# A change to a kernel

A Trainium2 kernel in Tile. Each change is traced through the code before it is run; then its result is given, and at the end why.

## The inputs

From the reference program:

~~~python
D_MODEL = 2048
BATCH = 1
SEQ = 256
DEPTH = 2
MEM_LEN = 256
N_HEADS = 12
MIX_WIDTH = 3 * D_MODEL // 4
HEAD_DIM = MIX_WIDTH // N_HEADS
DIFF_QK_DIM = HEAD_DIM // 2
N_KV_HEADS = 4
GQA_GROUP = N_HEADS // N_KV_HEADS
KV_WIDTH = N_KV_HEADS * HEAD_DIM
WINDOW = 128
BLOCK = 128
N_MEM_HEADS = 4
MEM_WIDTH = D_MODEL - MIX_WIDTH
MEM_HEAD_DIM = MEM_WIDTH // N_MEM_HEADS
D_FF = 4 * D_MODEL
N_BUCKETS = 32
MAX_DISTANCE = 128
RMS_EPS = 1e-6
NEG_INF = -1e30
N_LAYERS_A = (DEPTH + 1) // 2
N_LAYERS_B = DEPTH // 2
IN_A = 3 * MIX_WIDTH + MEM_WIDTH
IN_B = MIX_WIDTH + 2 * KV_WIDTH + MEM_WIDTH
kernel_name = "hybrid_diffattn_swa_sink_memxattn_encoder"
_drawn_inputs = setup_inputs
def setup_inputs(seed: int = 0) -> dict:
    key = jax.random.key(seed)
    ks = jax.random.split(key, 26)
    f32 = jnp.float32
    def w(k, shape, fan_in):
        return jax.random.normal(k, shape, f32) * fan_in ** -0.5
    def gain(k, shape):
        return 1.0 + 0.05 * jax.random.normal(k, shape, f32)
    x = jax.random.normal(ks[0], (BATCH, SEQ, D_MODEL), f32)
    mem = jax.random.normal(ks[1], (BATCH, MEM_LEN, D_MODEL), f32)
    offset = jax.random.randint(ks[2], (BATCH, 1), 0, 1024, dtype=jnp.int32)
    positions = offset + jnp.arange(SEQ, dtype=jnp.int32)[None, :]
    return {
        "x": x,
        "mem": mem,
        "positions": positions,
        "rel_bias": 0.5 * jax.random.normal(ks[3], (N_BUCKETS, N_HEADS), f32),
        "norm_attn": gain(ks[4], (DEPTH, D_MODEL)),
        "norm_mem": gain(ks[5], (DEPTH, D_MODEL)),
        "norm_mlp": gain(ks[6], (DEPTH, D_MODEL)),
        "w_in_a": w(ks[7], (N_LAYERS_A, D_MODEL, IN_A), D_MODEL),
        "a_q_norm": gain(ks[8], (N_LAYERS_A, DIFF_QK_DIM)),
        "a_k_norm": gain(ks[9], (N_LAYERS_A, DIFF_QK_DIM)),
        "a_lambda_q1": 0.1 * jax.random.normal(ks[10], (N_LAYERS_A, DIFF_QK_DIM), f32),
        "a_lambda_k1": 0.1 * jax.random.normal(ks[11], (N_LAYERS_A, DIFF_QK_DIM), f32),
        "a_lambda_q2": 0.1 * jax.random.normal(ks[12], (N_LAYERS_A, DIFF_QK_DIM), f32),
        "a_lambda_k2": 0.1 * jax.random.normal(ks[13], (N_LAYERS_A, DIFF_QK_DIM), f32),
        "a_subln": gain(ks[14], (N_LAYERS_A, HEAD_DIM)),
        "w_in_b": w(ks[15], (N_LAYERS_B, D_MODEL, IN_B), D_MODEL),
        "b_q_norm": gain(ks[16], (N_LAYERS_B, HEAD_DIM)),
        "b_k_norm": gain(ks[17], (N_LAYERS_B, HEAD_DIM)),
        "b_sink": 0.5 * jax.random.normal(ks[18], (N_LAYERS_B, N_HEADS), f32),
        "w_mem_kv": w(ks[19], (DEPTH, D_MODEL, 2 * MEM_WIDTH), D_MODEL),
        "m_q_norm": gain(ks[20], (DEPTH, MEM_HEAD_DIM)),
        "m_k_norm": gain(ks[21], (DEPTH, MEM_HEAD_DIM)),
        "w_out": w(ks[22], (DEPTH, MIX_WIDTH + MEM_WIDTH, D_MODEL), MIX_WIDTH + MEM_WIDTH),
        "w_up": w(ks[23], (DEPTH, D_MODEL, D_FF), D_MODEL),
        "w_down": w(ks[24], (DEPTH, D_FF, D_MODEL), D_FF),
    }
def setup_inputs(seed=0):
    import zlib
    import numpy as np
    out = dict(_drawn_inputs(seed))
    spreads = {}
    factors = {'norm_mem': 8.0,
     'a_lambda_q1': 8.0,
     'b_q_norm': 8.0,
     'b_k_norm': 8.0,
     'b_sink': 8.0,
     'm_q_norm': 8.0,
     'm_k_norm': 8.0,
     'a_lambda_q2': 3.134}
    for name, (base, spread) in spreads.items():
        noise = np.random.default_rng([zlib.crc32(name.encode()), seed]).standard_normal(out[name].shape)
        drawn = base * np.exp(spread * noise) if base else spread * noise
        out[name] = __import__('jax').numpy.asarray(drawn.astype(out[name].dtype))
    for name, factor in factors.items():
        out[name] = (out[name] * factor).astype(out[name].dtype)
    return out
~~~

## The kernel

This version passes the check below.

~~~python
import math
from collections import deque
from contextlib import ExitStack
import numpy as np
import concourse.bacc as bacc
import concourse.bass as bass
import concourse.tile as tile
from concourse import mybir
from concourse._compat import with_exitstack
from concourse.bass_utils import run_bass_kernel_spmd
from concourse.masks import make_identity
F32 = mybir.dt.float32
F32R = mybir.dt.float32r
BF16 = mybir.dt.bfloat16
I32 = mybir.dt.int32
AF = mybir.ActivationFunctionType
ALU = mybir.AluOpType
AX = mybir.AxisListType
P = 128
S = 256
D = 2048
KT = D // P
FF = 4 * D
EPS = 1e-6
NEG = -1e30
LOWEST = -3.0e38
GAP = 3
DIFF_AT = {5: 4, 4: 6}
BW = 14
OUT_FAST = ((5,), (4, 5))
WAIT = 2
MEM_AT = 3
MEM_GAP = 3
ROWS_AT = 6
PREP_AT = 9
BGAP = 4
SCORED = 4
RES_AT = 8
RES_GAP = 1
SQ_WAIT = 3
SINGLE = 4
AHEAD = 2
WARM = 10
FAST = (1, 3, 5, 7, 9, 11, 13, 15, 17, 19, 21, 23, 25, 27, 29)
LATE = (3, 5, 7, 9, 11, 13, 15, 17, 19, 21, 23, 25, 27)
AWAY = range(6, 12)
LATE_BLK = (9, 13, 17, 21, 25)
LOOK = 2
KEEP_AFTER = (2, 6)
MADE_GAP = 1
MADE = (3, 9, 15, 21, 27)
MADE_LATE = (7, 13, 19, 25)
LAM_INIT = 0.8 - 0.6 * math.exp(-0.3 * 0)
G_ATTN, G_MEM, G_MLP = 0, 2 * KT, 4 * KT
G_AQ, G_AK, G_BQ, G_BK = 96, 97, 98, 99
G_MQ, G_MK, G_SUB = 100, 102, 104
NG = 105
R_SINK = 256
R_POS = 268
NR = 524
@with_exitstack
def trunk(ctx: ExitStack, tc: tile.TileContext, xin, xtok, memin, memtok, posrel, gcol, rows,
          w_a, w_b, w_mem, w_out, w_up, w_down, out):
    nc = tc.nc
    cp = ctx.enter_context(tc.tile_pool(name="cp", bufs=1))
    wp = ctx.enter_context(tc.tile_pool(name="wp", bufs=4))
    xp = ctx.enter_context(tc.tile_pool(name="xp", bufs=1))
    tp = ctx.enter_context(tc.tile_pool(name="tp", bufs=1))
    pp = ctx.enter_context(tc.tile_pool(name="pp", bufs=4, space=bass.MemoryType.PSUM))
    dp = ctx.enter_context(tc.tile_pool(name="dp", bufs=1, space=bass.MemoryType.DRAM))
    uid = [0]
    def nm(s):
        uid[0] += 1
        return f"{s}{uid[0]}"
    def bank(tag="aux"):
        return pp.tile([P, 512], F32, tag=tag, name=nm(tag))
    def quad(tag, shape=(P, 2, 2, 256), dt=F32R):
        return xp.tile(list(shape), dt, tag=tag, name=nm(tag), bufs={"x2": 8, "h2": 6, "blk": 10}[tag])
    class Halves:
        def __init__(self, tag_of=lambda pair: "x2"):
            self.tag_of = tag_of
            self.pairs = {}
        def __getitem__(self, k):
            return self.pairs[k // 2][:, k % 2]
        def new(self, k):
            if k // 2 not in self.pairs:
                self.pairs[k // 2] = quad(self.tag_of(k // 2))
            return self[k]
    def blk(shape, dt):
        return quad("blk", shape, dt)
    def big(shape):
        return xp.tile(shape, F32, tag="big", name=nm("big"), bufs=1)
    def t2k(shape, dt=F32):
        return tp.tile(shape, dt, tag="t2k", name=nm("t2k"), bufs=6)
    def t1k():
        return tp.tile([P, 256], F32, tag="t1k", name=nm("t1k"), bufs=4)
    def small(n):
        return tp.tile([P, n], F32, tag="sm", name=nm("sm"), bufs=36)
    def as32(t):
        return t.bitcast(F32)
    gc = cp.tile([P, NG], F32, name="gc")
    nc.scalar.dma_start(gc[:, 0:KT], gcol[:, 0:KT])
    xt = cp.tile([P, 2, D], F32, name="xt")
    nc.scalar.preload_act_table_set("natural_log_exp_and_others")
    ident = cp.tile([P, P], F32, name="ident")
    make_identity(nc, ident)
    ones = cp.tile([P, P], F32, name="ones")
    nc.vector.memset(ones, 1.0)
    warm = bank()
    for _ in range(WARM):
        nc.tensor.matmul(warm[:, 0:P], lhsT=ones, rhs=ones, start=True, stop=True)
    r2 = cp.tile([P, 2], F32, name="r2")
    ssq = cp.tile([P, 2, 4], F32, name="ssq")
    gs = cp.tile([P, 5], F32, name="gs")
    neglam = cp.tile([P, 1], F32, name="neglam")
    rw = cp.tile([P, NR], F32, name="rw")
    def inv_sqrt(dst, src, n):
        y = small(n)
        nc.scalar.activation(y, src, AF.Ln)
        nc.scalar.activation(y, y, AF.Exp, scale=-0.5)
        e = small(n)
        nc.vector.tensor_tensor(e, y, y, op=ALU.mult)
        nc.vector.scalar_tensor_tensor(e, e, -0.5, src, op0=ALU.mult, op1=ALU.mult)
        nc.vector.scalar_tensor_tensor(dst, e, 1.5, y, op0=ALU.add, op1=ALU.mult)
    tasks = []
    clock = [0]
    scored = [0]
    class Stage:
        def __init__(self, f, gap, after=None, light=False):
            self.f = f
            self.gap = gap
            self.after = after
            self.light = light
        def __call__(self):
            self.f()
    def Scores(f):
        s = Stage(f, None)
        s.room = lambda: scored[0] < SCORED
        return s
    def Light(f, gap):
        return Stage(f, gap, gap, True)
    class Task:
        def __init__(self, stages, after=(), wait=0, gap=GAP, front=False):
            self.stages = deque(stages)
            self.after = list(after)
            self.gap = gap
            self.ready = clock[0] + wait
            tasks.insert(0 if front else len(tasks), self)
        def can(self):
            return all(not t.stages for t in self.after)
        def light(self):
            return getattr(self.stages[0], "light", False)
        def room(self):
            return getattr(self.stages[0], "room", lambda: True)()
        def step(self):
            done = self.stages.popleft()
            done()
            gap = getattr(done, "after", None)
            if gap is None:
                gap = getattr(self.stages[0], "gap", None) if self.stages else None
                gap = self.gap if gap is None else gap
            self.ready = clock[0] + gap
            if not self.stages:
                tasks.remove(self)
    def tick(n=1):
        clock[0] += 1
        for t in [t for t in tasks if t.light()]:
            if t.ready <= clock[0] and t.can():
                t.step()
        for _ in range(n):
            for t in tasks:
                if t.ready <= clock[0] and t.can() and t.room():
                    t.step()
                    break
    def flush(only=None):
        def left():
            return tasks if only is None else [t for t in only if t.stages]
        while left():
            t = left()[0]
            while not t.can():
                t = next(a for a in t.after if a.stages)
            t.step()
    weights = {"a": w_a, "b": w_b, "mem0": w_mem[0], "mem1": w_mem[1], "out0": w_out[0], "out1": w_out[1],
               "up0": w_up[0], "up1": w_up[1], "down0": w_down[0], "down1": w_down[1]}
    plan = deque()
    def plan_chunks(name, chunks):
        plan.extend((name, c, j) for c in chunks for j in range(8))
    def fast_pairs(name, h):
        if name.startswith("out"):
            return OUT_FAST[h]
        if name.startswith("down"):
            return LATE if (name, h) == ("down0", 1) else FAST
        return ()
    def made_pairs(name, h):
        if name.startswith("down"):
            return MADE_LATE if (name, h) == ("down0", 1) else MADE
        return ()
    def plan_pairs(name, n):
        plan.extend((name, h, j) for h in range(2) for j in range(2 * n))
    for layer, (name, chunks) in enumerate((("a", (6, 0, 3, 7, 1, 4, 8, 2, 5, 9)), ("b", (3, 4, 0, 1, 2, 5)))):
        plan_chunks(name, chunks)
        plan_chunks(f"mem{layer}", range(2))
        plan_pairs(f"out{layer}", 8)
        plan_chunks(f"up{layer}", range(16))
        plan_pairs(f"down{layer}", 32)
    ready = deque()
    behind = [None]
    done = [None]
    sums = {}
    slots = deque()
    def raw_quad(name, shape, taken=None):
        if name.startswith("out"):
            return quad("blk", shape, F32)
        taken.append(slots.popleft())
        t = taken[-1].rearrange("p k s -> p (k s)")
        return t.rearrange("p (a n) -> p a n", a=2) if len(shape) == 3 else t
    def sums_tag(key):
        if key[0] == "down0" and key[1] == 1:
            return "blk" if key[2] in LATE_BLK else "x2"
        return "blk" if key[0].startswith("out") else "x2"
    def first_sum(a, first, upper):
        nc.vector.tensor_tensor(a, first.rearrange("p (a n) -> p a n", a=2), upper.unsqueeze(1).broadcast_to([P, 2, 512]), op=ALU.add)
    def make_sum(name, h, j):
        box = {}
        def load(i):
            if i == 0:
                box["raw"] = quad("h2", (P, 1024), F32), t2k([P, 512])
            first, upper = box["raw"]
            with tc.issue_after(behind[0].ins):
                if i < 2:
                    nc.sync.dma_start(first[:, i * 512:(i + 1) * 512], weights[name][h, 2 * j][:, i * 512:(i + 1) * 512])
                else:
                    nc.sync.dma_start(upper, weights[name][h, 2 * j + 1][:, 512:1024])
        def add():
            first, upper = box["raw"]
            box["a"] = quad("h2", (P, 2, 512), F32)
            box["kept"] = dp.tile([P, 2, 512], F32, name=nm("madesum"))
            first_sum(box["a"], first, upper)
            made_in[name, h, j] = box["kept"]
            save(0)
        def save(i):
            nc.gpsimd.dma_start(box["kept"][:, i, :], box["a"][:, i, :])
        return Task([lambda: load(0), lambda: load(1), lambda: load(2), add, lambda: save(1)], gap=MADE_GAP)
    made_in = {}
    hidden_in, hids = {}, {}
    loaded = {}
    def load_pair(name, c, p, early=False):
        key = (name, c, p)
        if key in loaded or p not in fast_pairs(name, c) or early and len(slots) < 4:
            return
        src = weights[name][c]
        taken = []
        first = raw_quad(name, (P, 1024), taken)
        nc.sync.dma_start(first, src[2 * p])
        if key in made_in:
            a = raw_quad(name, (P, 2, 512), taken)
            nc.sync.dma_start(a, made_in[key])
            raw = t2k([P, 512])
            nc.sync.dma_start(raw, src[2 * p + 1][:, 0:512])
        else:
            a = None
            raw = raw_quad(name, (P, 1024), taken)
            nc.sync.dma_start(raw, src[2 * p + 1])
        loaded[key] = first, raw, a, taken
    def sum_pair(name, c, p):
        key = (name, c, p)
        first, raw, a, taken = loaded.pop(key)
        if a is None:
            a = raw_quad(name, (P, 2, 512), taken)
            first_sum(a, first, raw[:, 512:1024])
        b = raw_quad(name, (P, 2, 512), taken)
        nc.vector.tensor_tensor(b[:, 0, :], a[:, 1, :], first[:, 0:512], op=ALU.add)
        nc.vector.tensor_tensor(b[:, 1, :], b[:, 0, :], raw[:, 0:512], op=ALU.add)
        ah, al, bh, bl = [quad(sums_tag(key), (P, 2, 512)) for _ in range(4)]
        split(ah, al, a)
        split(bh, bl, b)
        sums[key] = (ah, al, bh, bl)
        slots.extend(taken)
    def load_hidden(k):
        if k in hidden_in and k not in hids:
            hids[k] = t2k([P, 512])
            nc.sync.dma_start(hids[k], hidden_in[k])
    def fetch(parts=1, lead=None):
        name, c, j = plan.popleft()
        src = weights[name][c, j]
        p = j // 2
        seven_ = p in fast_pairs(name, c)
        down = name.startswith("down")
        if seven_:
            load_pair(name, c, p)
            raw = loaded[name, c, p][j % 2]
        else:
            raw = wp.tile([P, 1024], F32, tag="raw", name=nm("raw"))
        if down and j % 2 == 0:
            load_hidden(p)
            for i in range(1, LOOK + 1):
                load_pair(name, c, p + i, True)
            load_hidden(p + 1)
        hi = wp.tile([P, 1024], F32R, tag="hi", name=nm("hi"))
        lo = wp.tile([P, 1024], F32R, tag="lo", name=nm("lo"))
        n = 1024 // parts
        if seven_:
            with tc.issue_after(done[0].ins):
                if j % 2 == 1:
                    split(hi[:, 0:512], lo[:, 0:512], raw[:, 0:512])
                    sum_pair(name, c, p)
                else:
                    split(hi, lo, raw)
        else:
            for i in range(parts):
                s = slice(i * n, (i + 1) * n)
                if lead is not None:
                    lead(i)
                behind[0] = nc.sync.dma_start(raw[:, s], src[:, s])
                done[0] = split(hi[:, s], lo[:, s], raw[:, s])
        ready.append(((name, c, j), hi, lo))
    def piece(name, c, j, lead=None):
        if lead is not None:
            fetch(2, lead)
            if j == 7:
                for _ in range(AHEAD):
                    fetch()
        else:
            while plan and len(ready) <= AHEAD:
                fetch()
        key, hi, lo = ready.popleft()
        assert key == (name, c, j), (key, name, c, j)
        return hi, lo
    def split_gain(hi, lo, src, g):
        nc.scalar.activation(hi, src, AF.Copy, scale=g)
        nc.vector.scalar_tensor_tensor(lo, src, g, as32(hi), op0=ALU.mult, op1=ALU.subtract)
    def split(hi, lo, src):
        nc.scalar.copy(hi, src)
        return nc.vector.tensor_tensor(lo, src, as32(hi), op=ALU.subtract)
    def make_x2(X2, k, src, g):
        t = X2.new(k)
        split_gain(t[:, 0, :], t[:, 1, :], src, g)
    def chunk_sq(c):
        for t in range(2):
            junk = t2k([P, 512])
            nc.scalar.activation(junk, xt[:, t, c * 512:(c + 1) * 512], AF.Square, accum_out=ssq[:, t, c:c + 1])
    def mean_sq():
        e1 = small(2)
        nc.vector.tensor_reduce(e1, ssq, axis=AX.X, op=ALU.add)
        nc.vector.tensor_scalar(e1, e1, 1.0 / D, EPS, op0=ALU.mult, op1=ALU.add)
        return e1
    def row_stats(st):
        e1 = mean_sq()
        nc.vector.tensor_scalar_mul(st[:, 0:2], e1, EPS)
        inv_sqrt(st[:, 2:4], e1, 2)
    def mlp_stats():
        nc.vector.reciprocal(r2, mean_sq())
    def to_features(c, X2, gain, tag):
        def two(i):
            pt = bank(tag)
            for dd in range(2):
                d = 4 * c + 2 * i + dd
                for t in range(2):
                    nc.tensor.transpose(out=pt[:, dd * S + t * P:dd * S + (t + 1) * P], in_=xt[:, t, d * P:(d + 1) * P], identity=ident)
            for dd in range(2):
                d = 4 * c + 2 * i + dd
                make_x2(X2, d, pt[:, dd * S:(dd + 1) * S], gc[:, gain + d:gain + d + 1])
        return Task([lambda: two(0), lambda: two(1)], wait=1, gap=1)
    def chunk_tok(w, c, X2, before=None, lead=None, steps=1):
        ps = [bank("mm") for _ in range(2)]
        for j in range(8):
            if before is not None:
                before(j)
            hi, lo = piece(w, c, j, lead and (lambda i: lead(2 * j + i)))
            for kk in range(2):
                for t in range(2):
                    k = 2 * j + kk
                    ws = slice(kk * 512, kk * 512 + 512)
                    xh = X2[k][:, 0, t * P:(t + 1) * P]
                    xl = X2[k][:, 1, t * P:(t + 1) * P]
                    nc.tensor.matmul(ps[t], lhsT=xh, rhs=hi[:, ws], start=(k == 0), stop=False)
                    nc.tensor.matmul(ps[t], lhsT=xh, rhs=lo[:, ws], start=False, stop=False)
                    nc.tensor.matmul(ps[t], lhsT=xl, rhs=hi[:, ws], start=False, stop=(k == KT - 1))
            tick(steps)
        return ps
    def chunk_out(w, c, nj, x2_of, tag, steps=1):
        ps = [bank(tag) for _ in range(4)]
        def cols(kk, o):
            return slice(kk * 512 + o * P, kk * 512 + (o + 1) * P)
        def hi_mm(o, k, hi, x2):
            nc.tensor.matmul(ps[o], lhsT=hi[:, cols(k % 2, o)], rhs=x2.rearrange("p a s -> p (a s)"),
                             start=(k == 0), stop=(k == 2 * nj - 1))
        def lo_mm(o, k, lo, x2):
            nc.tensor.matmul(ps[o][:, 256:512], lhsT=lo[:, cols(k % 2, o)], rhs=x2[:, 0, :], start=False, stop=False)
        for j in range(0, nj, 2):
            two = [piece(w, c, j + i) for i in range(2)]
            x2 = [x2_of(2 * j + i) for i in range(4)]
            if j == 0:
                for o in range(4):
                    hi_mm(o, 0, two[0][0], x2[0])
            for kk in range(4):
                for o in range(4):
                    lo_mm(o, 2 * j + kk, two[kk // 2][1], x2[kk])
            for kk in range(1 if j == 0 else 0, 4):
                for o in range(4):
                    hi_mm(o, 2 * j + kk, two[kk // 2][0], x2[kk])
            for _ in range(2):
                tick(steps)
        return ps
    LOWER, UPPER = slice(0, 512), slice(512, 1024)
    def three(acc_, first_, last_, x, w2, ws):
        nc.tensor.matmul(acc_, lhsT=x(0), rhs=w2[0][:, ws], start=first_, stop=False)
        nc.tensor.matmul(acc_, lhsT=x(0), rhs=w2[1][:, ws], start=False, stop=False)
        nc.tensor.matmul(acc_, lhsT=x(1), rhs=w2[0][:, ws], start=False, stop=last_)
    def one_of_eight(own, n, t, k, k_last, two, at):
        three(own[n][t], k == 0, k == k_last, lambda part: at(k % 2, t, part), two[(k + n) % 2], UPPER if n else LOWER)
    def differences(t2, h):
        v = t2k([P, 512])
        h4 = h.rearrange("p (a s) -> p a s", a=4)
        nc.vector.tensor_tensor(v[:, 0:256].rearrange("p (a s) -> p a s", a=2), h4[:, 0:4:3, :],
                                h4[:, 1:2, :].broadcast_to([P, 2, P]), op=ALU.subtract)
        nc.vector.tensor_tensor(v[:, 256:384], h[:, 384:512], v[:, 0:128], op=ALU.add)
        nc.vector.tensor_tensor(v[:, 384:512], h[:, 256:384], v[:, 256:384], op=ALU.subtract)
        split(t2[:, 0, :], t2[:, 1, :], v)
    def seven(own, side, first_, last_, two, sums2, at, t2):
        ah, al, bh, bl = [v.rearrange("p a n -> p (a n)") for v in sums2]
        def d(i):
            return lambda part: t2[:, part, i * P:(i + 1) * P]
        three(side[0], first_, last_, lambda part: at(0, 0, part), two[0], LOWER)
        three(own[0][0], False, False, lambda part: at(1, 0, part), two[1], LOWER)
        three(own[1][0], False, False, d(3), two[0], UPPER)
        three(side[1], first_, last_, d(0), (ah, al), UPPER)
        three(side[3], first_, last_, d(1), (ah, al), LOWER)
        three(side[2], first_, last_, d(2), (bh, bl), LOWER)
        three(own[0][1], False, False, lambda part: at(1, 1, part), (bh, bl), UPPER)
    def shared(side, add_to):
        q1, u2, u3, u4, u5 = [t2k([P, 512]) for _ in range(5)]
        nc.scalar.copy(q1, side[0])
        nc.vector.tensor_tensor(u2, side[2], q1, op=ALU.subtract)
        nc.vector.tensor_tensor(u4, side[1], u2, op=ALU.subtract)
        nc.vector.tensor_tensor(u3, u2, side[3], op=ALU.subtract)
        nc.vector.tensor_tensor(u5, u3, side[1], op=ALU.subtract)
        add_to(0, 0, q1)
        add_to(0, 1, u4)
        add_to(1, 0, u3)
        add_to(1, 1, u5)
    def norm_T(ps, st, nseg, g, later=False):
        dim = 512 // nseg
        qn = []
        hi = blk([P, 4, S], F32R)
        lo = blk([P, 4, S], F32R)
        def rows():
            ms = small(2 * nseg)
            rs = small(2 * nseg)
            for t in range(2):
                sq = t2k([P, 512])
                nc.scalar.activation(sq, ps[t], AF.Square)
                m = ms[:, t * nseg:(t + 1) * nseg]
                nc.vector.tensor_reduce(m, sq.rearrange("p (n d) -> p n d", d=dim), axis=AX.X, op=ALU.add)
                nc.vector.tensor_scalar(m, m, 1.0 / dim, st[:, t:t + 1], op0=ALU.mult, op1=ALU.add)
            inv_sqrt(rs, ms, 2 * nseg)
            for t in range(2):
                q = t2k([P, 512])
                nc.vector.tensor_tensor(q.rearrange("p (n d) -> p n d", d=dim), ps[t].rearrange("p (n d) -> p n d", d=dim),
                                        rs[:, t * nseg:(t + 1) * nseg].unsqueeze(2).broadcast_to([P, nseg, dim]), op=ALU.mult)
                qn.append(q)
        def tr():
            for t in range(2):
                pt = bank()
                for h in range(4):
                    nc.tensor.transpose(out=pt[:, h * P:(h + 1) * P], in_=qn[t][:, h * P:(h + 1) * P], identity=ident)
                ts = slice(t * P, (t + 1) * P)
                split_gain(hi[:, :, ts], lo[:, :, ts], pt.rearrange("p (h s) -> p h s", s=P), g)
        if not later:
            rows()
        return (hi, lo), Task([rows, tr][not later:], wait=WAIT, gap=WAIT)
    def val_f32(v, ps, st):
        for t in range(2):
            nc.scalar.activation(v[:, t, :], ps[t], AF.Copy, scale=st[:, 2 + t:3 + t])
    def val_split(ps, st):
        hi = blk([P, 2, 512], F32R)
        lo = blk([P, 2, 512], F32R)
        for t in range(2):
            split_gain(hi[:, t, :], lo[:, t, :], ps[t], st[:, 2 + t:3 + t])
        return hi, lo
    def transpose_p(p_of):
        pt = bank()
        for kt in range(2):
            for qt in range(2):
                nc.tensor.transpose(out=pt[:, kt * S + qt * P:kt * S + (qt + 1) * P], in_=p_of(qt)[:, kt * P:(kt + 1) * P], identity=ident)
        return pt
    def diff_head(hl, qT, kT, v, bias, H2, hg):
        box = {}
        def scores():
            scored[0] += 1
            box["s"] = []
            m = small(4)
            nm_ = small(4)
            sm = small(4)
            ps = [bank(), bank()]
            for qt in range(2):
                qs = slice(qt * P, (qt + 1) * P)
                for a, b in ((0, 0), (0, 1), (1, 0)):
                    for c in range(2):
                        r = slice(c * 64, c * 64 + 64)
                        nc.tensor.matmul(ps[c][:, qt * S:(qt + 1) * S], lhsT=qT[a][r, hl, qs], rhs=kT[b][r, hl, :],
                                         start=(a + b == 0), stop=(a == 1))
            for qt in range(2):
                s = t2k([P, 2, S])
                for c in range(2):
                    i = c * 2 + qt
                    nc.vector.tensor_tensor_reduce(s[:, c, :], ps[c][:, qt * S:(qt + 1) * S], bias[:, hg, qt, :], 1.0, LOWEST,
                                                   ALU.add, ALU.max, m[:, i:i + 1])
                    nc.vector.tensor_scalar_mul(nm_[:, i:i + 1], m[:, i:i + 1], -1.0)
                    nc.scalar.activation(s[:, c, :], s[:, c, :], AF.Exp, bias=nm_[:, i:i + 1], scale=1.0, accum_out=sm[:, i:i + 1])
                box["s"].append(s)
            box["sm"] = sm
        def weigh():
            sm = box["sm"]
            rec = small(2)
            nc.vector.reciprocal(rec, sm[:, 2:4])
            rho = small(2)
            nc.vector.scalar_tensor_tensor(rho, sm[:, 0:2], neglam[:, 0:1], rec, op0=ALU.mult, op1=ALU.mult)
            for qt in range(2):
                s = box["s"][qt]
                nc.vector.scalar_tensor_tensor(s[:, 0, :], s[:, 1, :], rho[:, qt:qt + 1], s[:, 0, :], op0=ALU.mult, op1=ALU.add)
        def values():
            scored[0] -= 1
            pt = transpose_p(lambda qt: box["s"][qt][:, 0, :])
            aT = t2k([P, 512])
            nc.scalar.copy(aT, pt)
            box["aT"] = aT
        def mix():
            sm = box["sm"]
            aT = box["aT"]
            po = bank()
            ss = small(2)
            for qt in range(2):
                o = po[:, qt * P:(qt + 1) * P]
                for kt in range(2):
                    nc.tensor.matmul(o, lhsT=aT[:, kt * S + qt * P:kt * S + (qt + 1) * P], rhs=v[:, kt, hl * P:(hl + 1) * P],
                                     start=(kt == 0), stop=(kt == 1))
            for qt in range(2):
                junk = t1k()
                nc.scalar.activation(junk[:, 0:P], po[:, qt * P:(qt + 1) * P], AF.Square, accum_out=ss[:, qt:qt + 1])
            s2 = small(2)
            nc.vector.scalar_tensor_tensor(s2, sm[:, 0:2], EPS, sm[:, 0:2], op0=ALU.mult, op1=ALU.mult)
            nc.vector.scalar_tensor_tensor(ss, ss, 1.0 / P, s2, op0=ALU.mult, op1=ALU.add)
            rs = small(2)
            inv_sqrt(rs, ss, 2)
            on = t1k()
            nc.vector.tensor_tensor(on.rearrange("p (a e) -> p a e", e=P), po[:, 0:S].rearrange("p (a e) -> p a e", e=P),
                                    rs.unsqueeze(2).broadcast_to([P, 2, P]), op=ALU.mult)
            box["on"] = on
        def finish():
            pt = bank()
            for qt in range(2):
                nc.tensor.transpose(out=pt[:, qt * P:(qt + 1) * P], in_=box["on"][:, qt * P:(qt + 1) * P], identity=ident)
            make_x2(H2, hg, pt[:, 0:S], gs[:, 4:5])
        return Scores(scores), Light(weigh, 3), values, mix, finish
    def plain_head(hl, kl, qT, kT, v, bias, sink, H2, hg):
        box = {}
        def scores():
            ps = bank()
            for qt in range(2):
                qs = slice(qt * P, (qt + 1) * P)
                o = ps[:, qt * S:(qt + 1) * S]
                nc.tensor.matmul(o, lhsT=qT[0][:, hl, qs], rhs=kT[0][:, kl, :], start=True, stop=False)
                nc.tensor.matmul(o, lhsT=qT[0][:, hl, qs], rhs=kT[1][:, kl, :], start=False, stop=False)
                nc.tensor.matmul(o, lhsT=qT[1][:, hl, qs], rhs=kT[0][:, kl, :], start=False, stop=True)
            s = t2k([P, 2, S])
            nmx = small(2)
            sm = small(2)
            if bias is not None:
                m = small(2)
                for qt in range(2):
                    nc.vector.tensor_tensor_reduce(s[:, qt, :], ps[:, qt * S:(qt + 1) * S], bias[:, hg, qt, :], 1.0, LOWEST,
                                                   ALU.add, ALU.max, m[:, qt:qt + 1])
                nc.vector.tensor_scalar(nmx, m, sink, -1.0, op0=ALU.max, op1=ALU.mult)
                src = s
            else:
                src = ps.rearrange("p (a k) -> p a k", k=S)
                nc.vector.tensor_reduce(nmx, src, axis=AX.X, op=ALU.max, negate=True)
            for qt in range(2):
                nc.scalar.activation(s[:, qt, :], src[:, qt, :], AF.Exp, bias=nmx[:, qt:qt + 1], scale=1.0, accum_out=sm[:, qt:qt + 1])
            if sink is not None:
                es = small(2)
                nc.scalar.activation(es, nmx, AF.Exp, bias=sink, scale=1.0)
                nc.vector.tensor_tensor(sm, sm, es, op=ALU.add)
            rec = small(2)
            nc.vector.reciprocal(rec, sm)
            for qt in range(2):
                nc.vector.tensor_scalar_mul(s[:, qt, :], s[:, qt, :], rec[:, qt:qt + 1])
            box["s"] = s
        def values():
            pt = transpose_p(lambda qt: box["s"][:, qt, :])
            ah = t2k([P, 512], F32R)
            al = t2k([P, 512], F32R)
            split(ah, al, pt)
            box["a"] = (ah, al)
        def finish():
            ah, al = box["a"]
            po = bank()
            o = po[:, 0:S]
            es = slice(kl * P, (kl + 1) * P)
            for kt in range(2):
                ks = slice(kt * S, (kt + 1) * S)
                nc.tensor.matmul(o, lhsT=v[0][:, kt, es], rhs=ah[:, ks], start=(kt == 0), stop=False)
                nc.tensor.matmul(o, lhsT=v[0][:, kt, es], rhs=al[:, ks], start=False, stop=False)
                nc.tensor.matmul(o, lhsT=v[1][:, kt, es], rhs=ah[:, ks], start=False, stop=(kt == 1))
            t = H2.new(hg)
            split(t[:, 0, :], t[:, 1, :], o)
        return scores, values, finish
    bkt = dp.tile([4, 64 * S], BF16, name="bkt")
    bsv = dp.tile([P, 12 * 2 * S], F32, name="bsv")
    tabs = {}
    def bias_distance():
        pr = cp.tile([P, 50], F32, name="posrel")
        with tc.issue_after(behind[0].ins):
            nc.sync.dma_start(pr, posrel)
        tabs["pr"] = pr
        pk, pq = pr[:, 0:2].bitcast(I32), rw[:, R_POS:R_POS + S].bitcast(I32)
        tabs["d"] = t2k([P, 2, S], I32)
        for t in range(2):
            nc.gpsimd.tensor_tensor(tabs["d"][:, t, :], pk[:, t:t + 1].broadcast_to([P, S]), pq, op=ALU.subtract)
    def bias_float():
        tabs["f"] = t2k([P, 2, S])
        with tc.issue_after(done[0].ins):
            nc.vector.tensor_copy(tabs["f"], tabs["d"])
    def bias_size():
        f, n, b = tabs["f"], t2k([P, 2, S]), t2k([P, 2, S])
        nc.vector.scalar_tensor_tensor(n, f, -1.0, f, op0=ALU.mult, op1=ALU.max)
        nc.vector.tensor_scalar_min(b, n, 8.0)
        tabs["n"], tabs["b"] = n, b
    def bias_steps(*at):
        for thr in at:
            nc.vector.scalar_tensor_tensor(tabs["b"], tabs["n"], float(thr), tabs["b"], op0=ALU.is_ge, op1=ALU.add)
    def bias_side():
        f = tabs["f"]
        nc.vector.tensor_scalar(f, f, 0.0, 16.0, op0=ALU.is_gt, op1=ALU.mult)
        bb = t1k().bitcast(BF16).rearrange("p (t k) -> p t k", k=S)
        nc.vector.tensor_tensor(bb, tabs["b"], f, op=ALU.add)
        nc.sync.dma_start(bkt.rearrange("(t g) (r k) -> (g r) t k", t=2, k=S), bb)
    def bias_table():
        tab = tabs["pr"][:, 2:50]
        parts = []
        for i in range(3):
            part = cp.tile([P, 48], BF16, name=f"tab{i}")
            nc.vector.tensor_copy(part, tab)
            if i < 2:
                nc.vector.tensor_tensor(tab, tab, part, op=ALU.subtract)
            parts.append(part)
        it = t1k()[:, 0:P].bitcast(I32)
        nc.gpsimd.iota(it.rearrange("p (b g) -> p b g", g=4), pattern=[[1, 32], [0, 4]], base=0, channel_multiplier=0)
        fl = t1k()[:, 0:P]
        nc.vector.tensor_copy(fl, it)
        itf = cp.tile([P, 1], F32, name="itf")
        nc.vector.tensor_tensor_reduce(fl, fl, ident, 1.0, 0.0, ALU.mult, ALU.add, itf)
        tabs["parts"], tabs["iota"] = parts, itf
    def bias_hot(i):
        oh = blk([P, 8, S], BF16)
        hot = oh.rearrange("p r q -> p (r q)")
        for g in range(4):
            nc.gpsimd.dma_start(hot[g::4, :], bkt[g:g + 1, i * 2048:(i + 1) * 2048].broadcast_to([32, 2048]))
        nc.vector.tensor_scalar(hot, hot, tabs["iota"][:, 0:1], None, op0=ALU.is_equal)
        tabs[i] = oh
    def bias_rows(i, bias):
        oh = tabs[i]
        for qt in range(2):
            ps = bank()
            for r in range(8):
                for n, part in enumerate(tabs["parts"]):
                    nc.tensor.matmul(ps[:, r * 48:(r + 1) * 48], lhsT=oh[:, r, qt * P:(qt + 1) * P], rhs=part, start=(n == 0), stop=(n == 2))
            (nc.scalar.copy if qt else nc.vector.tensor_copy)(
                bias[:, :, qt, :].rearrange("p h (g r) -> p h g r", r=64)[:, :, :, 8 * i:8 * i + 8],
                ps[:, 0:384].rearrange("p (r g h) -> p h g r", g=4, h=12))
    def bias_save(bias):
        nc.sync.dma_start(bsv, bias.rearrange("p h t k -> p (h t k)"))
    def bias_load():
        bias = big([P, 12, 2, S])
        nc.sync.dma_start(bias.rearrange("p h t k -> p (h t k)"), bsv)
        a = bias[:, :, 0, P:S]
        nc.gpsimd.affine_select(out=a, in_=a, pattern=[[0, 12], [-1, P]], compare_op=ALU.is_ge, fill=NEG, base=0, channel_multiplier=1)
        b = bias[:, :, 1, 0:P]
        nc.gpsimd.affine_select(out=b, in_=b, pattern=[[0, 12], [1, P]], compare_op=ALU.is_ge, fill=NEG, base=0, channel_multiplier=-1)
        return bias
    def load_rows():
        with tc.issue_after(behind[0].ins):
            nc.sync.dma_start(rw, rows.broadcast_to([P, NR]))
            nc.sync.dma_start(gc[:, KT:NG], gcol[:, KT:NG])
    def scalars():
        lv = rw[:, 0:256].rearrange("p (a b d) -> p a b d", a=2, b=2)
        pr = t1k()[:, 0:128].rearrange("p (a d) -> p a d", a=2)
        nc.vector.tensor_tensor(pr, lv[:, :, 0, :], lv[:, :, 1, :], op=ALU.mult)
        lm = small(2)
        nc.vector.tensor_reduce(lm, pr, axis=AX.X, op=ALU.add)
        le = small(2)
        nc.scalar.activation(le, lm, AF.Exp)
        nc.vector.tensor_tensor(neglam, le[:, 1:2], le[:, 0:1], op=ALU.subtract)
        nc.vector.tensor_scalar_add(neglam, neglam, -LAM_INIT)
        nc.vector.tensor_scalar_mul(gs[:, 0:1], gc[:, G_AQ:G_AQ + 1], 64 ** -0.5)
        nc.vector.tensor_scalar_mul(gs[:, 1:2], gc[:, G_BQ:G_BQ + 1], 128 ** -0.5)
        nc.vector.tensor_scalar_mul(gs[:, 2:4], gc[:, G_MQ:G_MQ + 2], 128 ** -0.5)
        nc.vector.tensor_scalar_mul(gs[:, 4:5], gc[:, G_SUB:G_SUB + 1], 1.0 - LAM_INIT)
    mst = cp.tile([P, 4], F32, name="mst")
    def mem_stats():
        msq = small(4)
        def load(i, box):
            box.append(quad("h2", (P, 1024), F32))
            with tc.issue_after(behind[0].ins):
                nc.sync.dma_start(box[0], memtok[:, i * 1024:(i + 1) * 1024])
        def square(i, box):
            nc.scalar.activation(box[0], box[0], AF.Square, accum_out=msq[:, i:i + 1])
        def means():
            e1 = small(2)
            nc.vector.tensor_reduce(e1, msq.rearrange("p (t a) -> p t a", a=2), axis=AX.X, op=ALU.add)
            nc.vector.tensor_scalar(e1, e1, 1.0 / D, EPS, op0=ALU.mult, op1=ALU.add)
            nc.vector.tensor_scalar_mul(mst[:, 0:2], e1, EPS)
            inv_sqrt(mst[:, 2:4], e1, 2)
        parts = []
        for i in range(4):
            box = []
            parts.append(Task([Light(lambda i=i, box=box: load(i, box), 0), Light(lambda i=i, box=box: square(i, box), MEM_GAP)],
                              parts[-1:], wait=MEM_AT, gap=0))
        Task([Light(means, 0)], parts)
    def mem_part(layer, qm, qd, H2):
        M2 = Halves()
        box = {}
        def before(j):
            if j % 2 == 0:
                raw = quad("h2", (P, 4, S), F32)
                nc.sync.dma_start(raw, memin[:, 512 * j:512 * j + 1024].rearrange("p (k s) -> p k s", s=S))
                box["raw"] = raw
            for k in (2 * j, 2 * j + 1):
                src = box["raw"][:, k % 4, :]
                make_x2(M2, k, src, gc[:, G_MEM + layer * KT + k:G_MEM + layer * KT + k + 1])
        ps = chunk_tok(f"mem{layer}", 0, M2, before)
        kT, kd = norm_T(ps, mst, 4, gc[:, G_MK + layer:G_MK + layer + 1], layer == 0)
        vbox = [None, None]
        heads = [plain_head(h, h, qm, kT, vbox, None, None, H2, 12 + h) for h in range(4)]
        firsts = [Task(h[:1], (qd, kd)) for h in heads]
        ps = chunk_tok(f"mem{layer}", 1, M2)
        flush([kd])
        vbox[0], vbox[1] = val_split(ps, mst)
        for i, h in enumerate(heads):
            done_heads[12 + i] = Task(h[1:], [firsts[i]])
    done_heads = {}
    def out_proj(layer, H2):
        X2 = Halves()
        diffs = {}
        for half_ in range(2):
            tag, other = ("mm", "aux") if half_ == 0 else ("aux", "mm")
            own = [[bank(tag) for _ in range(2)] for _ in range(2)]
            fast = fast_pairs(f"out{layer}", half_)
            def add_to(n, t, src):
                c = 2 * half_ + n
                d = xt[:, t, c * 512:(c + 1) * 512]
                nc.vector.tensor_tensor(d, src, d, op=ALU.add)
            for j in range(8):
                flush([done_heads[2 * j], done_heads[2 * j + 1]])
                if j == fast[0]:
                    flush()
                    side = [bank(other) for _ in range(4)]
                two = [piece(f"out{layer}", half_, 2 * j + i) for i in range(2)]
                pair = H2.pairs[j]
                def at(kk, t, part):
                    return pair[:, kk, part, t * P:(t + 1) * P]
                for i in [i for i, when in DIFF_AT.items() if half_ == 0 and when == j]:
                    flush([done_heads[2 * i], done_heads[2 * i + 1]])
                    src = as32(H2.pairs[i])
                    h = t2k([P, 512])
                    nc.vector.tensor_tensor(h.rearrange("p (k s) -> p k s", k=2), src[:, :, 0, :], src[:, :, 1, :], op=ALU.add)
                    diffs[i] = blk([P, 2, 512], F32R)
                    differences(diffs[i], h)
                if j in fast:
                    seven(own, side, j == fast[0], j == fast[-1], two, sums.pop((f"out{layer}", half_, j)), at, diffs[j])
                elif j < 7:
                    for kk in range(2):
                        for t in range(2):
                            for n in range(2):
                                one_of_eight(own, n, t, 2 * j + kk, KT - 1, two, at)
                else:
                    for n in range(2):
                        for t in range(2):
                            for kk in range(2):
                                one_of_eight(own, n, t, 2 * j + kk, KT - 1, two, at)
                if j == fast[-1]:
                    shared(side, add_to)
                for _ in range(2):
                    tick(2)
            for n in range(2):
                for t in range(2):
                    add_to(n, t, own[n][t])
                chunk_sq(2 * half_ + n)
                to_features(2 * half_ + n, X2, G_MLP + layer * KT, tag)
        return X2
    def mlp(layer, X2, last):
        hT = []
        kept = {}
        wide = big([P, 6, 4, S])
        slots.clear()
        slots.extend(wide[:, c - 6] for c in AWAY)
        hidden_in.clear()
        def hidden(j):
            return hT[j // 2].rearrange("p k s -> p (k s)")[:, (j % 2) * 512:(j % 2) * 512 + 512]
        def keep(j):
            t2 = quad("h2", (P, 2, 512))
            differences(t2, hidden(j))
            kept[j] = dp.tile([P, 2, 512], F32R, name=nm("kept"))
            nc.gpsimd.dma_start(kept[j], t2)
        to_make = [(f"down{layer}", h, j) for h in range(2) for j in made_pairs(f"down{layer}", h)]
        for c in range(16):
            for i in range(len(to_make) * c // 13, len(to_make) * (c + 1) // 13):
                if i < len(to_make):
                    make_sum(*to_make[i])
            ps = chunk_out(f"up{layer}", c, 8, lambda k: X2[k], "mm" if c % 2 == 0 else "aux", 2 if c == 0 else 1)
            if c == 0:
                mlp_stats()
            ht = wide[:, c - 6] if 6 <= c < 12 else blk([P, 4, S], F32)
            for o in range(4):
                t = t1k()
                nc.scalar.copy(t, ps[o][:, 256:512])
                nc.vector.tensor_tensor(t, ps[o][:, 0:256], t, op=ALU.add)
                nc.vector.scalar_tensor_tensor(ht[:, o, :], t, 0.0, t, op0=ALU.max, op1=ALU.mult)
            hT.append(ht)
            if c in AWAY:
                for i in range(2):
                    hidden_in[2 * c + i] = dp.tile([P, 512], F32, name=nm("hid"))
                    nc.gpsimd.dma_start(hidden_in[2 * c + i], hidden(2 * c + i))
            for j in (2 * c, 2 * c + 1):
                if any(j in fast_pairs(f"down{layer}", h) for h in range(2)):
                    Task([Light(lambda j=j: keep(j), 0)], wait=KEEP_AFTER[j % 2])
        N2 = Halves()
        def h2_of(j):
            t2 = quad("h2", (P, 2, 512))
            split(t2[:, 0, :], t2[:, 1, :], hids.pop(j) if j in hidden_in else hidden(j))
            return lambda kk, t, part: t2[:, part, kk * S + t * P:kk * S + (t + 1) * P]
        flush()
        for half_ in range(2):
            tag = "mm" if half_ == 0 else "aux"
            ps = [[bank(tag) for _ in range(2)] for _ in range(2)]
            chunks = (2 * half_, 2 * half_ + 1)
            fast = fast_pairs(f"down{layer}", half_)
            def add_to(n, t, src):
                c = chunks[n]
                d = xt[:, t, c * 512:(c + 1) * 512]
                nc.vector.scalar_tensor_tensor(d, src, r2[:, t:t + 1], d, op0=ALU.mult, op1=ALU.add)
                return c, d
            def finish(n, t):
                c, d = add_to(n, t, ps[n][t])
                if last:
                    nc.sync.dma_start(out[:, t * D + c * 512:t * D + (c + 1) * 512], d)
            held = []
            for j in range(32):
                if j == fast[0]:
                    side = [bank("aux" if half_ == 0 else "mm") for _ in range(4)]
                two = [piece(f"down{layer}", half_, 2 * j + i) for i in range(2)]
                at = h2_of(j)
                if last and half_ == 1 and j >= 30:
                    held.append((j, two, at))
                    continue
                if j in fast:
                    t2 = quad("h2", (P, 2, 512))
                    nc.gpsimd.dma_start(t2, kept[j])
                    seven(ps, side, j == fast[0], j == fast[-1], two, sums.pop((f"down{layer}", half_, j)), at, t2)
                else:
                    for kk in range(2):
                        for t in range(2):
                            for n in range(2):
                                one_of_eight(ps, n, t, 2 * j + kk, 4 * KT - 1, two, at)
                if j == fast[-1]:
                    shared(side, add_to)
                tick()
                tick()
            for n in range(2):
                for t in range(2):
                    for j, two, at in held:
                        for kk in range(2):
                            one_of_eight(ps, n, t, 2 * j + kk, 4 * KT - 1, two, at)
                    finish(n, t)
                if not last:
                    chunk_sq(chunks[n])
                    to_features(chunks[n], N2, G_ATTN + KT, tag)
        return N2
    X2 = Halves()
    st0 = cp.tile([P, 4], F32, name="st0")
    xs = {}
    def load_x(k, n):
        if k % 4 == 0:
            xs[k // 4] = xp.tile([P, 4, S], F32, tag="h2", name=nm("xs"), bufs=6)
        nc.sync.dma_start(xs[k // 4][:, k % 4:k % 4 + n, :], xin[:, S * k:S * (k + n)].rearrange("p (k s) -> p k s", s=S))
    def load_residual(c):
        cs = slice(c * 512, (c + 1) * 512)
        with tc.issue_after(behind[0].ins):
            nc.sync.dma_start(xt[:, :, cs], xtok.rearrange("p (t d) -> p t d", t=2)[:, :, cs])
    def first(k):
        if k < SINGLE:
            load_x(k, 1)
        elif k % 2 == 0:
            load_x(k, 2)
        make_x2(X2, k, xs[k // 4][:, k % 4, :], gc[:, G_ATTN + k:G_ATTN + k + 1])
    bias = big([P, 12, 2, S])
    prep = Task([Light(load_rows, 0), Light(bias_distance, 0), Light(bias_float, PREP_AT - ROWS_AT)]
                + [Light(f, 1) for f in (bias_size, scalars, lambda: bias_steps(12, 16), lambda: bias_steps(23, 32),
                                         lambda: bias_steps(46, 64, 91), bias_side, bias_table)], wait=ROWS_AT, gap=1)
    rows_done = [Task([lambda i=i: bias_hot(i), lambda i=i: bias_rows(i, bias)], [prep], wait=BW, gap=BGAP) for i in range(8)]
    Task([lambda: bias_save(bias)], rows_done)
    H2 = Halves(lambda pair: "h2" if pair < 6 else "x2")
    loads = Task([lambda c=c: load_residual(c) for c in range(4)], wait=RES_AT, gap=RES_GAP, front=True)
    for g in range(3):
        if g == 2:
            mem_stats()
        ps = chunk_tok("a", 6 + g, X2, lead=first if g == 0 else None)
        steps = 2 if g == 0 else 1
        v = blk([P, 2, 512], F32)
        if g == 0:
            for t in range(2):
                nc.scalar.copy(v[:, t, :], ps[t])
            def start_stats(v=v):
                row_stats(st0)
                val_f32(v, [v[:, t, :] for t in range(2)], st0)
            Task([lambda c=c: chunk_sq(c) for c in range(4)] + [start_stats], wait=SQ_WAIT, gap=1, front=True)
        else:
            val_f32(v, ps, st0)
        ps = chunk_tok("a", g, X2, steps=steps)
        qT, qd = norm_T(ps, st0, 8, gs[:, 0:1])
        ps = chunk_tok("a", 3 + g, X2)
        kT, kd = norm_T(ps, st0, 8, gc[:, G_AK:G_AK + 1])
        for h in range(4):
            done_heads[4 * g + h] = Task(diff_head(h, qT, kT, v, bias, H2, 4 * g + h), [qd, kd] + rows_done)
    ps = chunk_tok("a", 9, X2)
    qm, qd = norm_T(ps, st0, 4, gs[:, 2:3])
    mem_part(0, qm, qd, H2)
    X2 = out_proj(0, H2)
    X2 = mlp(0, X2, False)
    st1 = cp.tile([P, 4], F32, name="st1")
    H2 = Halves(lambda pair: "h2" if pair < 6 else "x2")
    bias = bias_load()
    ps = chunk_tok("b", 3, X2, steps=2)
    row_stats(st1)
    kT, kd = norm_T(ps, st1, 4, gc[:, G_BK:G_BK + 1])
    ps = chunk_tok("b", 4, X2)
    vv = val_split(ps, st1)
    for g in range(3):
        ps = chunk_tok("b", g, X2)
        qT, qd = norm_T(ps, st1, 4, gs[:, 1:2])
        for h in range(4):
            n = 4 * g + h
            done_heads[n] = Task(plain_head(h, n // 3, qT, kT, vv, bias, rw[:, R_SINK + n:R_SINK + n + 1], H2, n), [qd, kd])
    ps = chunk_tok("b", 5, X2)
    qm, qd = norm_T(ps, st1, 4, gs[:, 3:4])
    mem_part(1, qm, qd, H2)
    X2 = out_proj(1, H2)
    mlp(1, X2, True)
    flush()
def _pieces(w):
    n, k, m = w.shape
    return np.ascontiguousarray(
        w.reshape(n, k // 256, 2, P, m // 512, 512).transpose(0, 4, 1, 3, 2, 5)).reshape(n, m // 512, k // 256, P, 1024)
def _pairs(w):
    n, k, m = w.shape
    b = w.reshape(n, k // 256, 2, P, m // 1024, 2, 512).transpose(0, 4, 1, 2, 5, 3, 6)
    a = np.stack([np.concatenate([b[:, :, :, 0, 0], b[:, :, :, 1, 1]], axis=-1),
                  np.concatenate([b[:, :, :, 1, 0], b[:, :, :, 0, 1]], axis=-1)], axis=3)
    return np.ascontiguousarray(a).reshape(n, m // 1024, k // 128, P, 1024)
def _cols(v):
    n, d = v.shape
    return v.reshape(n * (d // P), P).T
def _token_major(x):
    return np.ascontiguousarray(x.reshape(2, P, D).transpose(1, 0, 2)).reshape(P, 2 * D)
def _feature_major(x):
    return np.ascontiguousarray(x.reshape(S, KT, P).transpose(2, 1, 0)).reshape(P, KT * S)
def kernel(**inputs):
    a = {k: np.asarray(v) for k, v in inputs.items()}
    two = lambda v: np.concatenate([v, v], axis=1).T
    gcol = np.concatenate(
        [_cols(a["norm_attn"]), _cols(a["norm_mem"]), _cols(a["norm_mlp"]), two(a["a_q_norm"]), two(a["a_k_norm"]),
         a["b_q_norm"].T, a["b_k_norm"].T, a["m_q_norm"].T, a["m_k_norm"].T, a["a_subln"].T], axis=1)
    pos = np.ascontiguousarray(a["positions"], dtype=np.int32)
    rel = np.zeros((P, 48), dtype=np.float32)
    for g in range(4):
        rel[g::4, 12 * g:12 * g + 12] = a["rel_bias"]
    rows = np.concatenate([a["a_lambda_q1"], a["a_lambda_k1"], a["a_lambda_q2"], a["a_lambda_k2"], a["b_sink"], pos.reshape(1, S).view(np.float32)], axis=1)
    arrays = {
        "xin": _feature_major(a["x"][0]),
        "xtok": _token_major(a["x"][0]),
        "memin": _feature_major(a["mem"][0]),
        "memtok": _token_major(a["mem"][0]),
        "posrel": np.concatenate([pos.reshape(2, P).T.copy().view(np.float32), rel], axis=1),
        "gcol": gcol,
        "rows": rows,
        "w_a": _pieces(a["w_in_a"])[0],
        "w_b": _pieces(a["w_in_b"])[0],
        "w_mem": _pieces(a["w_mem_kv"]),
        "w_out": _pairs(a["w_out"]),
        "w_up": _pieces(a["w_up"]),
        "w_down": _pairs(a["w_down"]),
    }
    nc = bacc.Bacc("TRN2", target_bir_lowering=False, num_devices=1)
    feed, args = {}, []
    for name, v in arrays.items():
        v = np.ascontiguousarray(v)
        feed[f"in_{name}"] = v
        args.append(nc.dram_tensor(f"in_{name}", v.shape, mybir.dt.from_np(v.dtype), kind="ExternalInput").ap())
    out = nc.dram_tensor("out", (P, 2 * D), F32, kind="ExternalOutput").ap()
    with tile.TileContext(nc) as tc:
        trunk(tc, *args, out)
    r = run_bass_kernel_spmd(nc, [feed], core_ids=[0])
    y = np.asarray(r.results[0]["out"]).reshape(P, 2, D)
    return np.ascontiguousarray(y.transpose(1, 0, 2)).reshape(1, S, D)
~~~

## The check

Each version is built for the chip and then run in the instruction-level simulator with its race detector on. The run must end, and the outputs must be finite and agree with the reference within bounds. A version can fail by a data race, a semaphore race, a deadlock, NaN or inf, wrong values, a read of memory that it has not written, or a refusal by the build. The simulator fills memory that was never written with NaN and refuses most reads of bytes that still belong to an earlier tile. Tile gives a tile its slot at its first write; tiles of one tag take their slots in the order in which the code first writes them, while other ready work may be reordered; a deadlock over slots is found when the kernel is built.

## Change 1, to the kernel above

~~~diff
--- before.py
+++ after.py
@@ -47,6 +47,7 @@
 LATE_BLK = (9, 13, 17, 21, 25)
 LOOK = 2
 KEEP_AFTER = (2, 6)
+AWAY_AFTER = (1, 4)
 MADE_GAP = 1
 MADE = (3, 9, 15, 21, 27)
 MADE_LATE = (7, 13, 19, 25)
@@ -278,7 +279,7 @@
         slots.extend(taken)
     def load_hidden(k):
         if k in hidden_in and k not in hids:
-            hids[k] = t2k([P, 512])
+            hids[k] = quad("h2", (P, 2, 512))
             nc.sync.dma_start(hids[k], hidden_in[k])
     def fetch(parts=1, lead=None):
         name, c, j = plan.popleft()
@@ -798,6 +799,11 @@
         hidden_in.clear()
         def hidden(j):
             return hT[j // 2].rearrange("p k s -> p (k s)")[:, (j % 2) * 512:(j % 2) * 512 + 512]
+        def put_away(j):
+            t2 = quad("h2", (P, 2, 512))
+            split(t2[:, 0, :], t2[:, 1, :], hidden(j))
+            hidden_in[j] = dp.tile([P, 2, 512], F32R, name=nm("hid"))
+            nc.gpsimd.dma_start(hidden_in[j], t2)
         def keep(j):
             t2 = quad("h2", (P, 2, 512))
             differences(t2, hidden(j))
@@ -820,15 +826,17 @@
             hT.append(ht)
             if c in AWAY:
                 for i in range(2):
-                    hidden_in[2 * c + i] = dp.tile([P, 512], F32, name=nm("hid"))
-                    nc.gpsimd.dma_start(hidden_in[2 * c + i], hidden(2 * c + i))
+                    Task([Light(lambda j=2 * c + i: put_away(j), 0)], wait=AWAY_AFTER[i])
             for j in (2 * c, 2 * c + 1):
                 if any(j in fast_pairs(f"down{layer}", h) for h in range(2)):
                     Task([Light(lambda j=j: keep(j), 0)], wait=KEEP_AFTER[j % 2])
         N2 = Halves()
         def h2_of(j):
-            t2 = quad("h2", (P, 2, 512))
-            split(t2[:, 0, :], t2[:, 1, :], hids.pop(j) if j in hidden_in else hidden(j))
+            if j in hidden_in:
+                t2 = hids.pop(j)
+            else:
+                t2 = quad("h2", (P, 2, 512))
+                split(t2[:, 0, :], t2[:, 1, :], hidden(j))
             return lambda kk, t, part: t2[:, part, kk * S + t * P:kk * S + (t + 1) * P]
         flush()
         for half_ in range(2):
~~~

### Trace

1. The diff, hunk by hunk.
 - `AWAY_AFTER = (1, 4)`: a host constant giving two tick delays.
 - `load_hidden`: `hids[k]` moves from tag `t2k` ([P, 512], F32) to tag `h2` ([P, 2, 512], `quad` default dtype F32R, 6 slots). The load stays `nc.sync.dma_start(hids[k], hidden_in[k])`.
 - `put_away(j)`: a new `h2` tile, filled by `split` (ScalarE copy, VectorE subtract), a new DRAM tile [P, 2, 512] F32R, and a store on `nc.gpsimd`.
 - The `c in AWAY` loop: two Light tasks replace two immediate stores of raw hidden values.
 - `h2_of`: for an away pair the loaded tile is used as it is; otherwise the tile is allocated and split as before.

2. Names and registration. `hidden_in[j]` used to be set straight after chunk c; now a task sets it. Could `load_hidden(k)` run before `hidden_in[k]` exists and skip? Keys are 12..23 (c = 6..11). `chunk_out` with nj = 8 ticks 2 per j pair, so 8 per chunk. The tasks of c = 11 become ready 1 and 4 ticks into chunk 12, and Light tasks run at every tick with no limit of one. Down fetches begin only near the end of chunk 15, by lookahead, and start at p = 0, 1. `flush()` also precedes the down loop. The keys exist in time; closed by `if t.ready <= clock[0] and t.can()`. The lambda binds `j=2 * c + i`, so no late binding occurs.

3. Is the raw hidden data still there when the delayed `put_away` reads it? `hidden(j)` for j = 12..23 is a view of `wide[:, c - 6]`. Those areas are overwritten only through `slots`, by `load_pair` and `sum_pair` for down pairs, the first being pair 1 in the lookahead from chunk 15. The reads of `put_away(23)` are traced in chunk 12, and `keep(23)` with wait 6 is also in chunk 12. Both come earlier in the code than any overwrite, so Tile's tracking of reads before writes covers them. Closed.

4. Values. Formerly: F32 hidden to DRAM, back, then `split` at use. Now: `split` first, hi in `t2[:, 0, :]` and lo in `t2[:, 1, :]`, stored, reloaded, and read by `t2[:, part, kk * S + t * P:...]`. Layout of parts and columns is the same. The reload reaches matmul with hi and lo as written, if the copies are legal. Closed for values. For the second half, `hids.pop(j)` has removed the key, so `load_hidden` loads again from `hidden_in`, which remains until the next `hidden_in.clear()`. Closed.

5. Slots of `h2` in the down loop: can six slots lock? `fetch` of an even item loads p and p + 1. At pair 10, `piece(20)` fetches item 22 (p = 11) and so loads hidden 12; then comes t2 of pair 10. At pair 11, item 24 loads 13; then t2 of 11 and the `kept` 11 tile. At pair 12, item 26 loads 14 and no other tile. At pair 13, item 28 loads 15; then `kept` 13.
 The order of first writes is 12, t10, 13, t11, k11, 14, 15, k13, 16, 17, k15. The seventh, 15, waits for an early slot such as t10, whose readers are matmuls of pair 10; the eighth waits for hidden 12 or t11, used by pairs 12 or 11. During pair 13 the live tiles are 13, 14, 15 and k13: four. The last trips, pair 22 onward, load 23 and nothing beyond. No tile's readers wait for a later tile of the tag. Closed.

6. Slots during the up chunks: `make_sum` holds `first` until its `add`, then `a` until two stores end. `put_away` and `keep` hold one tile each until their own store. The `put_away` tile's writers need only `hidden(j)`, and its reader is one gpsimd DMA. A `make_sum` `first` waiting for `a` needs one more slot while short-lived tiles drain on their own. At most a couple of `make_sum` tasks overlap, since ordinary stages take one step per tick and the earlier task is served first. No cycle shows.

7. Space: `h2` slots are unchanged at 4 KiB by 6 and `t2k` keeps its 6 slots. DRAM tiles double from 2 KiB to 4 KiB per partition row. SBUF does not grow. Closed.

8. Legality of the new operands. `split` into F32R tiles by ScalarE and VectorE in SBUF is ordinary. The store in `put_away`, `nc.gpsimd.dma_start(hidden_in[j], t2)`, has an F32R source and an F32R destination and is issued from GpSimd.
 The load is `nc.sync.dma_start(hids[k], hidden_in[k])`. Its destination is now `quad("h2", (P, 2, 512))`, whose signature has `dt=F32R`; its source is `dp.tile([P, 2, 512], F32R, ...)`. Source and destination dtypes are equal, so is this a plain copy that SP may issue? The Trainium skill's page "DMA: Bandwidth & Descriptors" says a float32r source is read as float32, so a DMA with a float32r destination always counts as a cast. A cast during DMA is tied to SWDGE, meaning GpSimd, and this is enforced at build time. Equal dtypes therefore do not help.

9. Test of that reading against the other DMAs. `raw_quad` gives F32 (`quad("blk", shape, F32)` or slices of the F32 `wide`); `make_sum` loads `quad("h2", (P, 1024), F32)`; memory loads use `quad("h2", (P, 4, S), F32)`; `xs` is F32; the old `hids` was a `t2k` F32. Every sync load has a non-F32R destination. The one F32R reload, `nc.gpsimd.dma_start(t2, kept[j])`, is on GpSimd. The new load is the only HWDGE DMA into F32R, so no line closes the suspicion.

10. Is the line reached? `fetch` calls `load_hidden` when `down and j % 2 == 0`; at p = 11 of `down0` half 0, `load_hidden(p + 1)` finds 12 in `hidden_in` and traces the DMA. It is unconditional on every build.

11. Weighing. Order, layout, slots and lifetimes close in steps 2 to 7. The certain fault is the SP-issued DMA into a float32r tile, met while the kernel is built, before any simulation. The forecast is a refusal by the build at the first `nc.sync.dma_start(hids[k], hidden_in[k])`.

Verdict before the run: the build refuses it (chance of passing: 5 in 100).

### Result

The version was refused by the build.

~~~text
ValueError: only gpsimd can initiate dmas that cast (dtypes that differ, or float32r to float32r), but attempted to cast in_=AP(tensor=Tile(name='hid1242_6189', shape=VecI64([128, 2, 512]), dtype=dt.float32r, base_partition=0, manual_sbuf_range=None, manual_base_name=None, donated_from=None), offset=0, ap=[[1024, 128], [512, 2], [1, 512]], const_val=None, runtime_checks=(), dep_tracking_offset=None) to out=AP(tensor=Tile(name='h21689_8541', shape=VecI64([128, 2, 512]), dtype=dt.float32r, base_partition=0, manual_sbuf_range=None, manual_base_name=None, donated_from=None), offset=0, ap=[[1024, 128], [512, 2], [1, 512]], const_val=None, runtime_checks=(), dep_tracking_offset=None)
  line 860, in mlp: two = [piece(f"down{layer}", half_, 2 * j + i) for i in range(2)]
  line 326, in piece: fetch()
  line 299, in fetch: load_hidden(p + 1)
  line 283, in load_hidden: nc.sync.dma_start(hids[k], hidden_in[k])
~~~

## Trying a fix

Step 8 found it: `hid1242_6189` is the DRAM tile `hidden_in[k]`, `h21689_8541` the tile `hids[k]`, both float32r and [128, 2, 512]. Line 283 in `load_hidden` issues their copy from sync; a repair must issue it from GpSimd, keeping the stored split.

~~~diff
--- before.py
+++ after.py
@@ -281,5 +281,5 @@
         if k in hidden_in and k not in hids:
             hids[k] = quad("h2", (P, 2, 512))
-            nc.sync.dma_start(hids[k], hidden_in[k])
+            nc.gpsimd.dma_start(hids[k], hidden_in[k])
     def fetch(parts=1, lead=None):
         name, c, j = plan.popleft()
~~~

The patched line has the engine and dtypes of the `kept[j]` reload, which builds in the passing kernel, and no other sync DMA writes float32r. The new risk is order on the GpSimd queue: a load may wait there for an `h2` slot. Its earlier holders are released by matmuls whose loads precede it, and at most four of six tiles are live around pair 13. A slot cycle hidden among `make_sum`, `keep` and `put_away` remains possible but unlikely. Chance of passing: 88 in 100.

The patched version passed the check.

The run confirms that the reload, started from GpSimd, passes build and simulator; the patched version was not run on a chip. The patch cures the fault and keeps `put_away`, the stored halves and the delayed tasks. It gives up starting this reload from SP by HWDGE: it now shares the GpSimd queue with the `kept[j]` reloads. No other DMA that the printed code starts from sync writes a float32r tile, and the feared slot cycle did not appear. The try's "must" says more than the run shows: other repairs that keep the stored split, such as float32 views at both ends of the sync DMA, were not tried.

## Why change 1 failed

Only gpsimd may start a DMA that casts, and float32r to float32r counts as a cast: the build's message says so, and so does the Trainium skill's page "DMA: Bandwidth & Descriptors". Before the change the same sync line was protected by F32 at both ends, `t2k([P, 512])` and `dp.tile([P, 512], F32, ...)`.

On a chip. The build refuses this version, so no program exists and nothing reaches a chip.

The trace in hindsight. Step 8 decided it; step 9 checked it against the other DMAs and step 10 reached the very call in the message. Step 5 has one false count: "pair 22 onward, load 23". Pair p fetches item 2p + 2 and so loads hidden p + 2, hence 23 is loaded at pair 21, and from pair 22 no hidden tile is loaded. Its slot order for pairs 10 to 13 recounts correctly. Its sentence "No tile's readers wait for a later tile of the tag" is too strong: hidden 12 is first written before t11 and k11, yet its readers, the matmuls of pair 12, add to the same `ps` banks after those of pair 11, which read t11 and k11. The argument needed there is a count: from 12 to k11 the order has five tiles, and from 13 to k13, the longest such span, it has six; both fit the six slots.

Step 6 rests on an estimate, "At most a couple of `make_sum` tasks overlap", not on a slot count. The build stopped the failing version at this DMA, so its slots, lifetimes and values were first tested in the patched version. That version keeps the same tiles and passed, which bears out the outcomes of steps 3 to 6, though not each argument in them.

To carry over. When a tile on either end of a DMA becomes float32r, check who starts it: a copy into float32r counts as a cast even from float32r, and only gpsimd may start it. Look also at default dtypes of helpers such as `quad`.
